# A change to a kernel

A Trainium2 kernel in Tile for eight cores. Each change is traced through the code before it is run; then its result is given, and at the end why.

## The inputs

From the reference program:

~~~python
D_MODEL = 1024
BATCH = 1
SEQ = 2048
DEPTH = 1
EPS = 1e-6
NEG_INF = -1e30
A_HEADS = 8
A_HEAD_DIM = 64
A_WIDTH = A_HEADS * A_HEAD_DIM
DILATED_PATTERNS = ((128, 1), (512, 4), (2048, 16))
A_BLOCK = 64
REL_BUCKETS = 32
REL_MAX_DISTANCE = 1024
B_HEADS = 8
B_Q_LORA = 256
B_KV_LORA = 128
B_QK_NOPE = 64
B_QK_ROPE = 32
B_V_DIM = 64
B_WIDTH = B_HEADS * B_V_DIM
ROPE_THETA = 10000.0
B_Q_BLOCK = 128
MIX_WIDTH = A_WIDTH + B_WIDTH
IN_PROJ_WIDTH = 3 * A_WIDTH + B_Q_LORA + B_KV_LORA + B_QK_ROPE
N_GROUPS = 4
EXPERTS_PER_GROUP = 8
N_EXPERTS = N_GROUPS * EXPERTS_PER_GROUP
TOP_K_IN_GROUP = 2
EXPERT_FF = 256
MOE_BLOCK = 128
kernel_name = "hymba_dilated_mla_hmoe_encoder"
_drawn_inputs = setup_float32
def setup_float32(seed: int = 0) -> dict:
    key = jax.random.key(0)
    ks = jax.random.split(key, 24)
    f32 = jnp.float32
    nrm = lambda k, shape, fan_in: jax.random.normal(k, shape, f32) * (fan_in ** -0.5)
    gain = lambda k, shape: 1.0 + 0.02 * jax.random.normal(k, shape, f32)
    return {
        "x": jax.random.normal(ks[0], (BATCH, SEQ, D_MODEL), f32),
        "g_attn_norm": gain(ks[1], (DEPTH, D_MODEL)),
        "w_in": nrm(ks[2], (DEPTH, D_MODEL, IN_PROJ_WIDTH), D_MODEL),
        "rel_bias": 0.5 * jax.random.normal(ks[3], (REL_BUCKETS, A_HEADS), f32),
        "g_q_latent": gain(ks[4], (DEPTH, B_Q_LORA)),
        "w_q_up": nrm(ks[5], (DEPTH, B_Q_LORA, B_HEADS * (B_QK_NOPE + B_QK_ROPE)), B_Q_LORA),
        "g_kv_latent": gain(ks[6], (DEPTH, B_KV_LORA)),
        "w_kv_up": nrm(ks[7], (DEPTH, B_KV_LORA, B_HEADS * (B_QK_NOPE + B_V_DIM)), B_KV_LORA),
        "g_out_a": gain(ks[8], (DEPTH, A_WIDTH)),
        "g_out_b": gain(ks[9], (DEPTH, B_WIDTH)),
        "w_out": nrm(ks[10], (DEPTH, MIX_WIDTH, D_MODEL), MIX_WIDTH),
        "g_ffn_norm": gain(ks[11], (DEPTH, D_MODEL)),
        "w_router_group": nrm(ks[12], (DEPTH, D_MODEL, N_GROUPS), D_MODEL),
        "b_router_group": 0.01 * jax.random.normal(ks[13], (DEPTH, N_GROUPS), f32),
        "w_router_expert": nrm(ks[14], (DEPTH, D_MODEL, N_EXPERTS), D_MODEL),
        "b_router_expert": 0.01 * jax.random.normal(ks[15], (DEPTH, N_EXPERTS), f32),
        "w_gate": nrm(ks[16], (DEPTH, N_EXPERTS, D_MODEL, EXPERT_FF), D_MODEL),
        "w_up": nrm(ks[17], (DEPTH, N_EXPERTS, D_MODEL, EXPERT_FF), D_MODEL),
        "w_down": nrm(ks[18], (DEPTH, N_EXPERTS, EXPERT_FF, D_MODEL), EXPERT_FF),
        "g_final": gain(ks[19], (D_MODEL,)),
    }
def setup_float32(seed=0):
    import zlib
    import numpy as np
    out = dict(_drawn_inputs(seed))
    spreads = {}
    factors = {'g_q_latent': 3.161,
     'g_out_a': 3.303,
     'g_out_b': 3.027,
     'g_ffn_norm': 2.773,
     'b_router_group': 5.816,
     'b_router_expert': 6.113,
     'g_final': 2.838}
    for name, (base, spread) in spreads.items():
        noise = np.random.default_rng([zlib.crc32(name.encode()), seed]).standard_normal(out[name].shape)
        drawn = base * np.exp(spread * noise) if base else spread * noise
        out[name] = __import__('jax').numpy.asarray(drawn.astype(out[name].dtype))
    for name, factor in factors.items():
        out[name] = (out[name] * factor).astype(out[name].dtype)
    return out
def setup_inputs():
    return {k: jnp.asarray(v).astype(jnp.bfloat16) for k, v in setup_float32(0).items()}
~~~

## The kernel

This version passes the check below. Parts that the changes do not touch are left out, as marked.

~~~python
import math
from contextlib import ExitStack
import ml_dtypes
import numpy as np
import concourse.bass as bass
from concourse import mybir
from concourse import replica_groups as rg
from concourse.bass_isa import ReduceOp
BF = mybir.dt.bfloat16
F32 = mybir.dt.float32
FR = mybir.dt.float32r
HF = mybir.dt.float16
U16 = mybir.dt.uint16
U32 = mybir.dt.uint32
AF = mybir.ActivationFunctionType
ALU = mybir.AluOpType
GROUPS = [list(range(8))]
EPS = 1e-6
CAP = 48
NEG = -1e30
BSHIFT = 12.0
ASHIFT = 4.0
LMIN, LMAX, PMAX, BRANGE = 2.0 ** -6, 2.0 ** 15, 60000.0, 5.0
LMAX_A = PMAX * math.exp(-BRANGE) * 0.99
FORCE = 0.0
COMPUTE = [mybir.EngineType.PE, mybir.EngineType.Activation, mybir.EngineType.DVE, mybir.EngineType.Pool]
PIECES = ((0, 0, 512), (0, 512, 1024), (1, 0, 1024))
RED_MAX = ReduceOp.max
def input_shard_spec():
    ax = ("core_a", "core_b", "hbm")
    return {
        "x": (None, ax, None),
        "rel_bias": (None, ax),
    }
def _bucket(rel):
    half, max_exact = 16, 8
    n = np.abs(rel)
    large = max_exact + (
        np.log(np.maximum(n, 1) / max_exact) / math.log(1024 / max_exact) * (half - max_exact)
    ).astype(np.int32)
    large = np.minimum(large, half - 1)
    return (np.where(rel > 0, half, 0) + np.where(n < max_exact, n, large)).astype(np.int32)
def _tables():
    p = np.arange(128)
    ident = np.eye(128)
    anti = ident[::-1]
    lstrict = (p[:, None] < p[None, :]).astype(np.float32)
    blk = (p[:, None] // 64 == p[None, :] // 64).astype(np.float32)
    dup = np.zeros((128, 128))
    for m in range(64, 128):
# ... lines 51 to 53 left out
    inv = 10000.0 ** (-(np.arange(16, dtype=np.float32) / 16))
    ang = np.arange(2048, dtype=np.float32)[:, None] * inv[None, :]
    cos, sin = np.cos(ang).T, np.sin(ang).T
    cos2, sin2 = np.concatenate([cos, cos]), np.concatenate([sin, sin])
# ... lines 58 to 70 left out
    e = np.arange(32)
    iperm = (np.arange(4)[:, None, None, None] * 384 + np.arange(3)[None, :, None, None] * 16 + np.arange(8)[None, None, :, None] * 48 + np.arange(16)[None, None, None, :])
    io = np.concatenate([e, 48 * (e // 4) + 384 * (e % 4), iperm.reshape(-1)])[None, :]
    return b(bfc), f(cs), b(oh.reshape(33, 1152)), np.ascontiguousarray(io.astype(np.float16))
def kernel(tc, ins, outs):
# ... lines 76 to 81 left out
    vA_d = nc.dram_tensor("vA_dram", [2048, 64], HF)
    u_d = nc.dram_tensor("u_dram", [3, 384], BF)
    out = outs[0]
    V, A, P, T = nc.vector, nc.scalar, nc.gpsimd, nc.tensor
    A.preload_act_table_set("natural_log_exp_and_others")
    pid = nc.sync.partition_id()
    def mm(o, l, r, start, stop, **k):
        return T.matmul(o, lhsT=l, rhs=r, start=start, stop=stop, **k)
    def rsqrt(t, src, scale, eps):
        A.activation(t, src, AF.Ln, scale=scale, bias=eps)
        A.activation(t, t, AF.Exp, scale=-0.5)
    def a2a(pairs, acquire):
        with tc.collective(replica_groups=GROUPS, shared_outs=acquire, sems=1) as cc:
            (r,) = cc.sems
            inc = 0
            for o, i, kw in pairs:
                inc += cc.remote_dma_broadcast_einops(o, i, remote_sem=r, **kw)
            cc.wait_inc(r, inc, acquire=acquire)
    keep = ExitStack()
    kpool = keep.enter_context(tc.sbuf_pool(name="keep", bufs=1))
    flags = kpool.tile([128, 8], F32, name="flags")
    onesf = kpool.tile([128, 1], F32, name="onesf")
    fsum = kpool.tile([1, 1], F32, name="fsum")
    fl1 = kpool.tile([1, 4], F32, name="fl1")
    flall = kpool.tile([1, 8, 4], F32, name="flall")
    fsum2 = kpool.tile([1, 2], F32, name="fsum2")
    fint = kpool.tile([1, 2], mybir.dt.int32, name="fint")
# ... lines 109 to 111 left out
    mhalf = kpool.tile([128, 1], F32, name="mhalf")
    P.memset(mhalf[:], -0.5)
    def run(safe):
        es = ExitStack()
        cpool = es.enter_context(tc.sbuf_pool(name="const", bufs=1))
        x_sb = cpool.tile([128, 2, 1024], BF, name="x_sb")
        xsrc = ins["x"][0].rearrange("(t p) d -> p t d", p=128)
        nc.sync.dma_start(out=x_sb[:, 0, :], in_=xsrc[:, 0, :])
        bfc = cpool.tile([128, 768], BF, name="bfc")
# ... lines 121 to 123 left out
        g19 = cpool.tile([19, 128], BF, name="g19")
        g8 = cpool.tile([8, 128], BF, name="g8")
        nc.scalar.dma_start(out=g8[:], in_=ins["g_attn_norm"][0].rearrange("(k p) -> k p", p=128))
        gT = cpool.tile([128, 19], F32, name="gT")
        eps = cpool.tile([128, 3], F32, name="eps")
# ... lines 129 to 131 left out
        identf = cpool.tile([128, 128], F32, name="identf")
        bfr = cpool.tile([128, 384], FR, name="bfr")
        onesr, blkr, dupr = (bfr[:, i * 128 : (i + 1) * 128] for i in range(3))
        EB = cpool.tile([128, 3, 256], F32, name="EB")
        ecap = cpool.tile([128, 1], F32, name="ecap")
# ... lines 137 to 142 left out
        w_inr = wpool.tile([128, 8, 1952], FR, name="w_inr")
        wq = wpool.tile([128, 2, 768], BF, name="wq")
        wkv = wpool.tile([128, 1024], BF, name="wkv")
        cs = wpool.tile([128, 2, 256], F32, name="cs")
        def load_w(c0, c1, engs):
            ws = wpool.tile([128, 8, c1 - c0], BF, name="ws", tag="ws", bufs=3)
            nc.sync.dma_start(out=ws[:], in_=w_src[:, :, c0:c1])
            for e, k0 in zip(engs, (0, 4)):
                (A.copy if e is A else e.tensor_copy)(w_inr[:, k0 : k0 + 4, c0:c1], ws[:, k0 : k0 + 4, :])
        load_w(1536, 1792, (A, V))
        load_w(1792, 1952, (A, P))
# ... lines 154 to 156 left out
        tp0 = ps1.tile([128, 8], BF, name="tp0", tag="tp", bufs=2)
        T.transpose(tp0[:], g8[:], ident[0:8, 0:8])
        V.tensor_copy(gT[:, 0:8], tp0[:])
        hT = wpool.tile([128, 8, 256], FR, name="hT")
        sqx = wpool.tile([128, 8, 256], FR, name="sqx", tag="sqx")
        rs = wpool.tile([128, 2], F32, name="rs")
        for tt in range(2):
            tp = ps1.tile([128, 8, 128], BF, name="tp", tag="tp", bufs=2)
# ... lines 165 to 176 left out
        for tt in range(2):
            sq = wpool.tile([128, 1024], BF, name="sq", tag="rl", bufs=1)
            A.activation(sq[:], x_sb[:, tt, :], AF.Square, accum_out=rs[:, tt : tt + 1])
        rsqrt(rs[:], rs[:], 1.0 / 1024, eps[:, 0:1])
        prr = ps1.tile([128, 256], F32, name="prr", tag="tp", bufs=2)
        for k in range(8):
            mm(prr[:], onesr, sqx[:, k, :], k == 0, k == 7)
        Rr = wpool.tile([128, 256], F32, name="Rr")
        e2 = wpool.tile([128, 256], F32, name="e2")
        V.tensor_scalar(e2[:], prr[:], scalar1=EPS / 1024, scalar2=EPS * EPS, op0=ALU.mult, op1=ALU.add)
        tp1 = ps1.tile([128, 19], BF, name="tp1", tag="tp", bufs=2)
# ... lines 188 to 190 left out
        wqe = wpool.tile([128, 2, 8, 128], FR, name="wqe", tag="wqe")
        wq4 = wq[:].rearrange("p k (h c) -> p k h c", h=8)
        for kk in range(2):
            P.tensor_copy(wqe[:, kk, :, 0:96], wq4[:, kk])
            P.tensor_scalar(wqe[:, kk, :, 96:112], wq4[:, kk, :, 80:96], scalar1=-1.0, scalar2=None, op0=ALU.mult)
            P.tensor_copy(wqe[:, kk, :, 112:128], wq4[:, kk, :, 64:80])
        wkr = wpool.tile([128, 8, 64], FR, name="wkr")
        P.tensor_copy(wkr[:, :, 0:32], w_inr[:, :, 1920:1952].bitcast(F32))
        P.tensor_scalar(wkr[:, :, 32:48], w_inr[:, :, 1936:1952].bitcast(F32), scalar1=-1.0, scalar2=None, op0=ALU.mult)
        P.tensor_copy(wkr[:, :, 48:64], w_inr[:, :, 1920:1936].bitcast(F32))
        wkvr = wpool.tile([128, 1024], FR, name="wkvr")
        P.tensor_copy(wkvr[:], wkv[:])
        wkv4 = wkvr[:].rearrange("p (h c) -> p h c", h=8)
        pcq = ps1.tile([128, 2, 256], F32, name="pcq", tag="mm", bufs=4)
# ... lines 205 to 207 left out
        pkv = ps1.tile([128, 2, 256], F32, name="pkv", tag="mm", bufs=4)
# ... lines 209 to 212 left out
        sql = wpool.tile([128, 3, 256], FR, name="sql", tag="sql", bufs=1)
        A.activation(sql[:, 0:2, :], pcq[:], AF.Square)
        A.activation(sql[:, 2, :], pkv[:, 0, :], AF.Square)
        pss = ps1.tile([128, 2, 256], F32, name="pss", tag="mm", bufs=4)
# ... lines 217 to 219 left out
        rl = wpool.tile([128, 2, 256], F32, name="rl", tag="rl", bufs=1)
# ... lines 221 to 224 left out
        cqn = wpool.tile([128, 3, 256], FR, name="cqn", tag="cqn", bufs=1)
# ... lines 226 to 229 left out
        krc = wpool.tile([64, 256], FR, name="krc")
        V.tensor_tensor(out=krc[:], in0=pkv[0:64, 1, :], in1=cs[0:64, 1, :], op=ALU.mult)
        pkr = ps1.tile([128, 256], F32, name="pkr", tag="tp", bufs=2)
        mm(pkr[:], dupr[0:64, :], krc[:], True, True)
        kr_sb = wpool.tile([128, 256], FR, name="kr_sb")
        A.copy(kr_sb[64:128, :], pkr[64:128, :])
        qB_sb = wpool.tile([128, 8, 256], FR, name="qB_sb")
        for hp in range(4):
            ps = ps1.tile([128, 2, 256], F32, name="ps", tag="mm", bufs=4)
# ... lines 239 to 242 left out
        kB_sb = wpool.tile([64, 8, 256], FR, name="kB_sb", tag="sqx")
        for hp in range(4):
            ps = ps1.tile([64, 2, 256], F32, name="ps", tag="mm", bufs=4)
# ... lines 246 to 248 left out
        vB_sb = wpool.tile([128, 8, 2, 64], HF, name="vB_sb")
        for tt in range(2):
            ps = ps1.tile([128, 512], F32, name="ps", tag="mm", bufs=4)
# ... lines 252 to 255 left out
        QB = apool.tile([128, 8, 256], FR, name="QB")
        KB = apool.tile([128, 8, 256], FR, name="KB")
        VB = apool.tile([128, 16, 65], HF, name="VB")
# ... lines 259 to 264 left out
        ohb = wpool.tile([33, 1152], BF, name="ohb", tag="cqn", bufs=1)
        nc.scalar.dma_start(out=ohb[:], in_=oh_d[:, :])
        rb = wpool.tile([33, 1], BF, name="rb")
        V.memset(rb[:], 1.0)
        nc.scalar.dma_start(out=rb[0:32, :], in_=ins["rel_bias"][:, :])
        u_sb = wpool.tile([1, 1152], BF, name="u_sb", tag="sql", bufs=1)
        for i in range(3):
            up = ps1.tile([1, 384], F32, name="up", tag="tp", bufs=2)
# ... lines 273 to 275 left out
        hank = wpool.tile([128, 3, 256], BF, name="hank", tag="sql", bufs=1)
        for i in range(3):
            nc.scalar.dma_start(out=hank[:, i, :], in_=bass.AP(u_d, i * 384, [[1, 128], [1, 256]]))
        for i in range(3):
            ep = ps1.tile([128, 256], F32, name="ep", tag="tp", bufs=2)
# ... lines 281 to 283 left out
        V.reciprocal(ecap[:], ecap[:])
        V.tensor_scalar(ecap[:], ecap[:], scalar1=PMAX, scalar2=None, op0=ALU.mult)
        if not safe:
            brow = ps1.tile([1, 32], F32, name="brow", tag="tp", bufs=2)
            mm(brow[:], rb[0:32, :], ident[0:32, 0:32], True, True)
            bmm = wpool.tile([1, 2], F32, name="bmm")
            V.tensor_reduce(out=bmm[:, 0:1], in_=brow[:], axis=mybir.AxisListType.X, op=ALU.max)
            V.tensor_reduce(out=bmm[:, 1:2], in_=brow[:], axis=mybir.AxisListType.X, op=ALU.min)
            V.tensor_tensor(out=bmm[:, 0:1], in0=bmm[:, 0:1], in1=bmm[:, 1:2], op=ALU.subtract)
            V.tensor_scalar(flags[0:1, 5:6], bmm[:, 0:1], scalar1=BRANGE, scalar2=None, op0=ALU.is_le)
        qk_sb = wpool.tile([128, 8, 256], FR, name="qk_sb", tag="wqe")
        for c in range(4):
            ps = ps1.tile([128, 2, 256], F32, name="ps", tag="mm", bufs=4)
# ... lines 297 to 304 left out
        QKA = apool.tile([64, 2, 2560], FR, name="QKA")
# ... lines 306 to 309 left out
        v_sb = wpool.tile([128, 8, 2, 64], HF, name="v_sb")
        for tt in range(2):
            ps = ps1.tile([128, 512], F32, name="ps", tag="mm", bufs=4)
# ... lines 313 to 315 left out
        VA = apool.tile([128, 3, 16, 128], HF, name="VA")
# ... lines 317 to 320 left out
        Vst = apool.tile([128, 2, 1024], HF, name="Vst")
# ... lines 322 to 327 left out
        WG = lw.tile([128, 8, 4, 256], BF, name="WG")
        WU = lw.tile([128, 8, 4, 256], BF, name="WU")
        br_b = lw.tile([128, 40], BF, name="br_b")
        gfi = lw.tile([128, 1024], BF, name="gfi")
        iot = lw.tile([128, 1600], HF, name="iot")
# ... lines 333 to 336 left out
        x1 = mp.tile([128, 2, 1024], F32, name="x1")
        h2b = mp.tile([128, 2, 1024], BF, name="h2b")
        gate = mp.tile([128, 2, 2], F32, name="gate")
        eid = mp.tile([128, 2, 2], F32, name="eid")
        Mk = mp.tile([128, 2, 2, 32], F32, name="Mk")
        Msum = mp.tile([128, 2, 32], BF, name="Msum")
        slot = mp.tile([128, 2, 2], F32, name="slot")
        p5 = ExitStack()
        t5 = p5.enter_context(tc.sbuf_pool(name="t5", bufs=1, reuse_waits="tile"))
        WOr = t5.tile([128, 8, 1024], FR, name="WOr")
        wr_b = t5.tile([128, 8, 36], BF, name="wr_b")
        wr = t5.tile([128, 8, 40], F32, name="wr")
        gff = t5.tile([128, 1024], BF, name="gff")
        M_sb = t5.tile([128, 8, 256], FR, name="M_sb")
        MX = t5.tile([128, 8, 256], FR, name="MX")
# ... lines 352 to 354 left out
        for hh in range(8):
            WO = t5.tile([128, 1024], BF, name="WO", tag=("h2", "h2f")[hh % 2])
            for ab in range(2):
                r0 = ab * 512 + hh * 64
                nc.sync.dma_start(out=WO[ab * 64 : ab * 64 + 64], in_=ins["w_out"][0, r0 : r0 + 64, :])
            P.tensor_scalar(WOr[:, hh, :], WO[:], scalar1=gT[:, 11 + hh : 12 + hh], scalar2=None, op0=ALU.mult)
        nc.sync.dma_start(out=wr_b[:, :, 0:4], in_=ins["w_router_group"][0].rearrange("(k p) c -> p k c", p=128))
        nc.sync.dma_start(out=wr_b[:, :, 4:36], in_=ins["w_router_expert"][0].rearrange("(k p) c -> p k c", p=128))
# ... lines 363 to 367 left out
        def load_experts(q=nc.sync, rank=pid):
            for j in range(4):
                q.dma_start(out=WG[:, :, j, :], in_=ins["w_gate"][0, bass.ds(rank * 4 + j, 1)].rearrange("o (k p) f -> p (o k) f", p=128))
                q.dma_start(out=WU[:, :, j, :], in_=ins["w_up"][0, bass.ds(rank * 4 + j, 1)].rearrange("o (k p) f -> p (o k) f", p=128))
        load_experts()
        P.tensor_scalar(gfi[:], gfi[:], scalar1=32.0, scalar2=None, op0=ALU.mult)
        P.tensor_scalar(gff[:], gff[:], scalar1=32.0, scalar2=None, op0=ALU.mult)
        P.memset(wr[:, :, 4:8], 0.0)
        P.memset(br_b[:, 4:8], -1e30)
        P.tensor_copy(wr[:, :, 0:4], wr_b[:, :, 0:4])
        P.tensor_copy(wr[:, :, 8:40], wr_b[:, :, 4:36])
        zer = ap3.tile([128, 512], BF, name="zer")
        V.memset(zer[:], 0.0)
        jobs = []
        for pi, d in ((0, 1), (1, 4), (2, 16)):
            L = 2048 // d
# ... lines 384 to 388 left out
        groups = []
        while jobs:
            cnt = 1024 // jobs[0][5]
            groups.append(jobs[:cnt])
# ... lines 393 to 395 left out
        def zero(banks):
            for b in banks:
                mm(b[:], zer[:, 0:128], zer[:], True, False, skip_group_check=True)
        def a_scores(grp):
            pi, d, n = grp[0][0], grp[0][1], grp[0][5]
            S = psS.tile([128, 1024], F32, name="S", tag="S")
            for s, (_, _, rr, j, w0, _, L, vt) in enumerate(grp):
                k0 = 256 + rr + d * 128 * j
                q0 = 256 + rr + d * w0
                mm(S[:, s * n : s * n + n], QKA[:, 1, k0 : k0 + d * 127 + 1 : d], QKA[:, 0, q0 : q0 + d * (n - 1) + 1 : d], True, True)
            return S
        def a_values(grp, Pt, acc):
            pi, d, n = grp[0][0], grp[0][1], grp[0][5]
            for s, (_, _, rr, j, w0, _, L, vt) in enumerate(grp):
                lo, hi = max(0, w0), min(L, w0 + n)
                bs = 512 // d
                a = lo
                while a < hi:
                    b2 = min(hi, (a // bs + 1) * bs)
                    bk = a // bs
                    c0 = rr + d * a - 512 * bk
                    mm(acc[bk][:, c0 : c0 + d * (b2 - a - 1) + 1 : d], VA[:, pi, vt, :], Pt[:, s * n + a - w0 : s * n + b2 - w0], False, False, skip_group_check=True)
                    a = b2
        def a_main(acc):
            zero(acc)
            for grp in groups:
                pi, d, n, ns = grp[0][0], grp[0][1], grp[0][5], len(grp)
                S = a_scores(grp)
                Et = ap3.tile([128, 1024], F32, name="Et", tag="Et", bufs=2)
                A.activation(Et[:], S[:], AF.Exp, scale=0.125)
                Pt = ap3.tile([128, 1024], HF, name="Pt", tag="Pt", bufs=3)
                eb = EB[:, pi, :] if d < 16 else EB[:, pi, 64:192]
                V.scalar_tensor_tensor(out=Pt[:].rearrange("p (s n) -> p s n", s=ns), in0=Et[:].rearrange("p (s n) -> p s n", s=ns), scalar=ecap[:], in1=eb.unsqueeze(1).to_broadcast([128, ns, n]), op0=ALU.min, op1=ALU.mult)
                a_values(grp, Pt, acc)
        def a_safe(acc):
            hk = ap3.tile([128, 3, 256], BF, name="hk", tag="Pt", bufs=3)
# ... lines 432 to 434 left out
            S = psS.tile([128, 1024], F32, name="S", tag="S")
            for i in range(3):
                mm(S[:, i * 256 : i * 256 + 256], anti, hk[:, i, :], True, True)
            V.tensor_copy(bias, S[:, 0:768].rearrange("p (i n) -> p i n", i=3))
            V.memset(MXq, -3e38)
            for step in range(2):
                for grp in groups:
                    pi, d, n, ns = grp[0][0], grp[0][1], grp[0][5], len(grp)
                    S = a_scores(grp)
                    Et = ap3.tile([128, 1024], F32, name="Et", tag="Et", bufs=2)
                    eb = bias[:, pi, :] if d < 16 else bias[:, pi, 64:192]
                    V.scalar_tensor_tensor(out=Et[:].rearrange("p (s n) -> p s n", s=ns), in0=S[:].rearrange("p (s n) -> p s n", s=ns), scalar=0.125, in1=eb.unsqueeze(1).to_broadcast([128, ns, n]), op0=ALU.mult, op1=ALU.add)
                    for s, (_, _, rr, j, w0, _, L, vt) in enumerate(grp):
                        lo, hi = max(0, w0), min(L, w0 + n)
                        mq = MXq[:, rr + d * lo : rr + d * (hi - 1) + 1 : d]
                        e = Et[:, s * n + lo - w0 : s * n + hi - w0]
                        if step:
                            V.tensor_tensor(out=e, in0=e, in1=mq, op=ALU.subtract)
                        else:
                            V.tensor_tensor(out=mq, in0=e, in1=mq, op=ALU.max)
                    if step:
                        Pt = ap3.tile([128, 1024], HF, name="Pt", tag="Pt", bufs=3)
                        A.activation(Pt[:], Et[:], AF.Exp)
                        a_values(grp, Pt, acc)
                if not step:
                    for h in range(2):
                        Et = ap3.tile([128, 1024], F32, name="Et", tag="Et", bufs=2)
                        P.partition_all_reduce(Et[:], MXq[:, h * 1024 : h * 1024 + 1024], 128, RED_MAX)
                        V.tensor_copy(MXq[:, h * 1024 : h * 1024 + 1024], Et[:])
                    zero(acc)
        def a_fin(acc):
            chk = t5.tile([64, 3, 4], F32, name="chk", tag="chk")
            for b in (3, 2, 1, 0):
                lr = ap3.tile([64, 512], F32, name="lr", tag="lr", bufs=2)
                A.activation(lr[:], acc[b][64:128, :], AF.Ln, accum_out=chk[:, 0, b : b + 1])
                A.activation(lr[:], lr[:], AF.Exp, scale=-1.0, accum_out=chk[:, 1, b : b + 1])
                V.tensor_tensor(out=M_sb[0:64, b * 2 : b * 2 + 2, :].rearrange("p a b -> p (a b)"), in0=acc[b][0:64, :], in1=lr[:], op=ALU.mult)
                V.tensor_reduce(out=chk[:, 2, b : b + 1], in_=lr[:], axis=mybir.AxisListType.X, op=ALU.min)
            return chk
        KBf = KB[:].rearrange("p r n -> p (r n)")
        sc = 96.0 ** -0.5
        def b_scores(c, kt):
            S = psS.tile([128, 1024], F32, name="S", tag="S")
            for s in range(2):
                mm(S[:, s * 512 : s * 512 + 512], KBf[:, kt * 128 : kt * 128 + 128], QB[:, s * 4 : s * 4 + 4, c * 128 : c * 128 + 128], True, True)
            return S
        def b_values(kt, Pt, ac):
            for i in range(8):
                mm(ac[i // 4][:, (i % 4) * 65 : (i % 4) * 65 + 65], Pt[:, i * 128 : i * 128 + 128], VB[:, kt, :], False, False, skip_group_check=True)
        def b_main(c, ac, filler=None):
            zero(ac)
            for kt in range(16):
                S = b_scores(c, kt)
                Pt = ap3.tile([128, 1024], HF, name="Pt", tag="Pt", bufs=3)
                Et = ap3.tile([128, 1024], F32, name="Et", tag="Et", bufs=2)
                A.activation(Et[:], S[:], AF.Exp, scale=sc, bias=eps[:, 1:2])
                V.tensor_scalar(Pt[:], Et[:], scalar1=PMAX, scalar2=None, op0=ALU.min)
                b_values(kt, Pt, ac)
                if filler is not None and kt > 4 and kt % 2:
                    next(filler, None)
        def b_safe(c, ac):
            v8 = lambda t: t[:].rearrange("p (r n) -> p r n", r=8)
            V.memset(MXh, -3e38)
            for kt in range(16):
                S = b_scores(c, kt)
                V.tensor_tensor(out=MXh, in0=v8(S), in1=MXh, op=ALU.max)
            mi = ap3.tile([128, 1024], F32, name="Et", tag="Et", bufs=2)
            V.tensor_copy(v8(mi), MXh)
            mo = ap3.tile([128, 1024], F32, name="Et", tag="Et", bufs=2)
            P.partition_all_reduce(mo[:], mi[:], 128, RED_MAX)
            V.tensor_copy(MXh, v8(mo))
            zero(ac)
            for kt in range(16):
                S = b_scores(c, kt)
                Et = ap3.tile([128, 1024], F32, name="Et", tag="Et", bufs=2)
                V.tensor_tensor(out=v8(Et), in0=v8(S), in1=MXh, op=ALU.subtract)
                Pt = ap3.tile([128, 1024], HF, name="Pt", tag="Pt", bufs=3)
                A.activation(Pt[:], Et[:], AF.Exp, scale=sc)
                b_values(kt, Pt, ac)
        def b_fin(c, ac, tp_tile):
            sl = slice(c * 128, c * 128 + 128)
            acv = [ac[b][:, 0:260].rearrange("p (i c) -> p i c", c=65) for b in range(2)]
            r8 = t5.tile([128, 3, 2, 4], F32, name="r8", tag="r8", bufs=2)
            for b in range(2):
                V.reciprocal(r8[:, 0, b, :], acv[b][:, :, 64])
            Mn = t5.tile([128, 8, 64], F32, name="Mn", tag="Mn")
            for b in range(2):
                V.tensor_tensor(out=Mn[:, b * 4 : b * 4 + 4, :], in0=acv[b][:, :, 0:64], in1=r8[:, 0, b, :].unsqueeze(2).to_broadcast([128, 4, 64]), op=ALU.mult)
            for b in range(2):
                tb = tp_tile()
                for i in range(4):
                    T.transpose(tb[0:64, i * 128 : i * 128 + 128], Mn[:, b * 4 + i, :], identf[:])
                V.tensor_copy(M_sb[64:128, b * 4 : b * 4 + 4, sl], tb[0:64, :].rearrange("p (i n) -> p i n", i=4))
            return r8
        def b_ok(r8, dst):
            V.tensor_scalar(r8[:, 1], r8[:, 0], scalar1=1.0 / LMIN, scalar2=None, op0=ALU.is_le)
            V.scalar_tensor_tensor(out=r8[:, 2], in0=r8[:, 0], scalar=1.0 / LMAX, in1=r8[:, 1], op0=ALU.is_ge, op1=ALU.mult, accum_out=dst)
        def a_ok(chk, dst):
            V.tensor_scalar(chk[:, 1, :], chk[:, 1, :], scalar1=512.0, scalar2=None, op0=ALU.is_le)
            V.scalar_tensor_tensor(out=chk[:, 1, :], in0=chk[:, 0, :], scalar=1e30, in1=chk[:, 1, :], op0=ALU.is_le, op1=ALU.mult)
            V.scalar_tensor_tensor(out=chk[:, 0, :], in0=chk[:, 2, :], scalar=1.0 / LMAX_A, in1=chk[:, 1, :], op0=ALU.is_ge, op1=ALU.mult, accum_out=dst)
        mkw = dict(rearrange="R p S n -> S p R n")
        def p5_tt(tt):
            sl = slice(tt * 128, tt * 128 + 128)
            MXf = MX[:, :, sl].bitcast(F32)
            sqm = t5.tile([128, 8, 128], FR, name="sqm", tag="sqm", bufs=1)
            V.tensor_tensor(out=sqm[:, 0:5], in0=MXf[:, 0:5], in1=MXf[:, 0:5], op=ALU.mult)
            A.activation(sqm[:, 5:8], MXf[:, 5:8], AF.Square)
            pn = psB.tile([128, 128], F32, name="pn", tag="p5", bufs=2)
            for hh in (5, 6, 7, 0, 1, 2, 3, 4):
                mm(pn[:], blkr, sqm[:, hh, :], hh == 5, hh == 4)
            rn = t5.tile([128, 128], F32, name="rn", tag="rn")
            rsqrt(rn[:], pn[:], 1.0 / 512, eps[:, 0:1])
            mxn = t5.tile([128, 8, 128], FR, name="mxn", tag="mxn")
            for q in range(2):
                hs = slice(q * 4, q * 4 + 4)
                V.tensor_tensor(out=mxn[:, hs], in0=MXf[:, hs], in1=rn[:].unsqueeze(1).to_broadcast([128, 4, 128]), op=ALU.mult)
            yield
            for nn in range(2):
                ns = slice(nn * 512, nn * 512 + 512)
                po = psB.tile([128, 512], F32, name="po", tag="p5", bufs=2)
                for hh in range(8):
                    mm(po[:], mxn[:, hh, :], WOr[:, hh, ns], hh == 0, hh == 7)
                V.tensor_tensor(out=x1[:, tt, ns], in0=po[:], in1=x_sb[:, tt, ns], op=ALU.add)
            yield
            sq5 = t5.tile([128, 1024], BF, name="sq5", tag="sqm", bufs=1)
            ss5 = t5.tile([128, 3], F32, name="ss5", tag="ss5", bufs=2)
            xg = t5.tile([128, 1024], F32, name="xg", tag="h2")
            h2f = t5.tile([128, 8, 128], F32, name="h2f", tag="h2f")
            for nn in range(2):
                ns = slice(nn * 512, nn * 512 + 512)
                V.tensor_tensor(out=xg[:, ns], in0=x1[:, tt, ns], in1=gff[:, ns], op=ALU.mult)
                A.activation(sq5[:, ns], x1[:, tt, ns], AF.Square, accum_out=ss5[:, nn : nn + 1])
                pt = psB.tile([128, 4, 128], F32, name="pt", tag="p5", bufs=2)
                for k in range(4):
                    T.transpose(pt[:, k, :], xg[:, (nn * 4 + k) * 128 : (nn * 4 + k + 1) * 128], identf[:])
                (V.tensor_copy if nn else A.copy)(h2f[:, nn * 4 : nn * 4 + 4, :], pt[:])
            yield
            P.tensor_scalar(ss5[:, 2:3], ss5[:, 0:1], scalar1=ss5[:, 1:2], scalar2=1024 * EPS, op0=ALU.add, op1=ALU.add)
            P.tensor_tensor(out=ss5[:, 2:3], in0=ss5[:, 2:3], in1=mhalf[:], op=ALU.pow)
            pr = psB.tile([128, 40], F32, name="pr", tag="p5", bufs=2)
            for k in range(8):
                mm(pr[:], h2f[:, k, :], wr[:, k, :], k == 0, k == 7)
            A.activation(h2b[:, tt, :], xg[:], AF.Copy, scale=ss5[:, 2:3])
            lg = t5.tile([128, 40], F32, name="lg", tag="lg", bufs=2)
            V.scalar_tensor_tensor(out=lg[:], in0=pr[:], scalar=ss5[:, 2:3], in1=br_b[:], op0=ALU.mult, op1=ALU.add)
            yield
            gm = t5.tile([128, 8], F32, name="gm", tag="gm", bufs=2)
            gi = t5.tile([128, 8], U32, name="gi", tag="gi", bufs=2)
            V.max(gm[:], lg[:, 0:8])
            V.max_index(gi[:], gm[:], lg[:, 0:8])
            sm = t5.tile([128, 8], F32, name="sm", tag="smm", bufs=2)
            V.tensor_copy(sm[:, 2:3], gi[:, 0:1])
            ohg = t5.tile([128, 4], F32, name="ohg", tag="ohg", bufs=2)
            V.tensor_scalar(ohg[:], iota32[:, 0:4], scalar1=sm[:, 2:3], scalar2=-1.0, op0=ALU.is_equal, op1=ALU.add)
            lm = t5.tile([128, 32], F32, name="lm", tag="lm", bufs=2)
            V.scalar_tensor_tensor(out=lm[:].rearrange("p (g e) -> p g e", g=4), in0=ohg[:].unsqueeze(2).to_broadcast([128, 4, 8]), scalar=1e30, in1=lg[:, 8:40].rearrange("p (g e) -> p g e", g=4), op0=ALU.mult, op1=ALU.add)
            em = t5.tile([128, 8], F32, name="em", tag="em", bufs=2)
            ei = t5.tile([128, 8], U32, name="ei", tag="ei", bufs=2)
            V.max(em[:], lm[:])
            V.max_index(ei[:], em[:], lm[:])
            V.tensor_copy(eid[:, tt, :], ei[:, 0:2])
            yield
            V.tensor_tensor(out=Mk[:, tt], in0=iota32.unsqueeze(1).to_broadcast([128, 2, 32]), in1=eid[:, tt, :].unsqueeze(2).to_broadcast([128, 2, 32]), op=ALU.is_equal)
            V.tensor_tensor(out=Msum[:, tt, :], in0=Mk[:, tt, 0, :], in1=Mk[:, tt, 1, :], op=ALU.add)
            pR = psB.tile([128, 32], F32, name="pR", tag="p5", bufs=2)
            mm(pR[:], lstrict, Msum[:, tt, :], True, tt == 0)
            if tt:
                mm(pR[:], ones, Msum[:, 0, :], False, True)
            rk = t5.tile([128, 2, 2, 32], F32, name="rk", tag="rk", bufs=2)
            q = t5.tile([128, 4, 2], F32, name="q", tag="q8", bufs=2)
            V.tensor_tensor(out=rk[:, 0], in0=Mk[:, tt], in1=tabS.unsqueeze(1).to_broadcast([128, 2, 32]), op=ALU.mult)
            V.tensor_reduce(out=q[:, 1, :], in_=rk[:, 0], axis=mybir.AxisListType.X, op=ALU.add)
            V.tensor_tensor(out=rk[:, 1], in0=Mk[:, tt], in1=pR[:].unsqueeze(1).to_broadcast([128, 2, 32]), op=ALU.mult)
            V.tensor_reduce(out=q[:, 0, :], in_=rk[:, 1], axis=mybir.AxisListType.X, op=ALU.add)
            V.tensor_scalar(q[:, 2, :], q[:, 0, :], scalar1=float(CAP), scalar2=4096.0, op0=ALU.is_ge, op1=ALU.mult)
            V.tensor_tensor(out=q[:, 3, :], in0=q[:, 0, :], in1=q[:, 1, :], op=ALU.add)
            V.tensor_tensor(out=slot[:, tt, :], in0=q[:, 3, :], in1=q[:, 2, :], op=ALU.add)
            if not safe:
                P.tensor_tensor(out=flags[:, tt : tt + 1], in0=q[:, 2, 0:1], in1=q[:, 2, 1:2], op=ALU.add)
                P.tensor_scalar(q[:, 2, :], q[:, 0, :], scalar1=2.0 * CAP, scalar2=-4096.0, op0=ALU.is_ge, op1=ALU.mult)
                P.tensor_tensor(out=flags[:, 6 + tt : 7 + tt], in0=q[:, 2, 0:1], in1=q[:, 2, 1:2], op=ALU.add)
            V.tensor_scalar(sm[:, 0:1], gm[:, 0:1], scalar1=-1.0, scalar2=None, op0=ALU.mult)
            eg = t5.tile([128, 4], F32, name="eg", tag="eg", bufs=2)
            A.activation(eg[:], lg[:, 0:4], AF.Exp, bias=sm[:, 0:1], accum_out=sm[:, 1:2])
            V.tensor_tensor(out=sm[:, 3:4], in0=em[:, 1:2], in1=em[:, 0:1], op=ALU.subtract)
            A.activation(sm[:, 4:5], sm[:, 3:4], AF.Exp)
            V.scalar_tensor_tensor(out=sm[:, 5:6], in0=sm[:, 4:5], scalar=1.0, in1=sm[:, 1:2], op0=ALU.add, op1=ALU.mult)
            V.reciprocal(gate[:, tt, 0:1], sm[:, 5:6])
            V.tensor_tensor(out=gate[:, tt, 1:2], in0=gate[:, tt, 0:1], in1=sm[:, 4:5], op=ALU.mult)
        psO_banks = lambda p: [p.tile([128, 512], F32, name="acc", tag="acc", bufs=4) for _ in range(4)]
        tb_tile = lambda: psB.tile([128, 512], F32, name="tb", tag="p5", bufs=2)
        ac_tiles = lambda: [psB.tile([128, 512], F32, name="ac", tag="ac", bufs=2) for _ in range(2)]
        m_pair = lambda c: (MX[64:128, :, c * 128 : c * 128 + 128].bitcast(F32), M_sb[64:128, :, c * 128 : c * 128 + 128].bitcast(F32), mkw)
        m_pairA = (MX[0:64].bitcast(F32), M_sb[0:64].bitcast(F32), mkw)
        if safe:
            pA = ExitStack()
            acc = psO_banks(pA.enter_context(tc.psum_pool(name="psO", bufs=4, reuse_waits="tile")))
            a_safe(acc)
            a_fin(acc)
            pA.close()
            psB = p3.enter_context(tc.psum_pool(name="psB", bufs=1, reuse_waits="tile"))
            for c in range(2):
                ac = ac_tiles()
                b_safe(c, ac)
                b_fin(c, ac, tb_tile)
            a2a([m_pairA, m_pair(0), m_pair(1)], [MX[:]])
            for tt in range(2):
                for _ in p5_tt(tt):
                    pass
        else:
            pB0 = ExitStack()
            psB = pB0.enter_context(tc.psum_pool(name="psB0", bufs=1, reuse_waits="tile"))
            ac = ac_tiles()
            b_main(0, ac)
            b_ok(b_fin(0, ac, tb_tile), flags[:, 2:3])
            a2a([m_pair(0)], [m_pair(0)[0]])
            pB0.close()
            pA = ExitStack()
            acc = psO_banks(pA.enter_context(tc.psum_pool(name="psO", bufs=4, reuse_waits="tile")))
            a_main(acc)
            a_ok(a_fin(acc), flags[0:64, 4:5])
            a2a([m_pairA], [MX[0:64]])
            pA.close()
            psB = p3.enter_context(tc.psum_pool(name="psB", bufs=1, reuse_waits="tile"))
            gen = p5_tt(0)
            ac = ac_tiles()
            b_main(1, ac, gen)
            b_ok(b_fin(1, ac, tb_tile), flags[:, 3:4])
            a2a([m_pair(1)], [m_pair(1)[0]])
            for _ in gen:
                pass
            for _ in p5_tt(1):
                pass
        p3.close()
        p3o.close()
        p5.close()
        if safe:
            mp2 = es.enter_context(tc.sbuf_pool(name="moe2", bufs=1, reuse_waits="tile"))
            act_warm = mp2.tile([128, 1], F32, name="act_warm")
            t7 = es.enter_context(tc.sbuf_pool(name="t7", bufs=1, reuse_waits="tile"))
            p7 = ExitStack()
            ps7 = p7.enter_context(tc.psum_pool(name="ps7", bufs=1, reuse_waits="tile"))
            WDe = mp2.tile([128, 2, 2, 1024], BF, name="WDe")
            hTt = mp2.tile([128, 8, 256], BF, name="hTt")
            ysum = mp2.tile([128, 2, 2, 512], F32, name="ysum")
            accY = lambda tt, nn: ysum[:, tt, nn, :]
            ge = mp2.tile([128, 2, 32], F32, name="ge")
            V.memset(ysum[:], 0.0)
            for tt in range(2):
                V.tensor_scalar(ge[:, tt, :], Mk[:, tt, 0, :], scalar1=gate[:, tt, 0:1], scalar2=None, op0=ALU.mult)
                V.scalar_tensor_tensor(out=ge[:, tt, :], in0=Mk[:, tt, 1, :], scalar=gate[:, tt, 1:2], in1=ge[:, tt, :], op0=ALU.mult, op1=ALU.add)
                for k in range(8):
                    pt = ps7.tile([128, 128], BF, name="pt", tag="dn", bufs=2)
                    T.transpose(pt[:], h2b[:, tt, k * 128 : k * 128 + 128], ident)
                    V.tensor_copy(hTt[:, k, tt * 128 : tt * 128 + 128], pt[:])
            for e in range(32):
                nc.sync.dma_start(out=WG[:, :, e % 4, :], in_=ins["w_gate"][0, e].rearrange("(k p) f -> p k f", p=128))
                nc.sync.dma_start(out=WU[:, :, e % 4, :], in_=ins["w_up"][0, e].rearrange("(k p) f -> p k f", p=128))
                nc.sync.dma_start(out=WDe[:, e % 2], in_=ins["w_down"][0, e].rearrange("(f p) n -> p f n", p=128))
                act = t7.tile([128, 2, 256], BF, name="act", tag="act", bufs=2)
                for f in range(2):
                    pg = ps7.tile([128, 256], F32, name="pg", tag="pg", bufs=2)
                    pu = ps7.tile([128, 256], F32, name="pu", tag="pu", bufs=2)
                    for w, o in ((WG, pg), (WU, pu)):
                        for k in range(8):
                            mm(o[:], w[:, k, e % 4, f * 128 : f * 128 + 128], hTt[:, k, :], k == 0, k == 7)
                    sg = t7.tile([128, 256], F32, name="sg", tag="sg", bufs=2)
                    A.activation(sg[:], pg[:], AF.Silu)
                    V.tensor_tensor(out=act[:, f, :], in0=sg[:], in1=pu[:], op=ALU.mult)
                for tt in range(2):
                    for nn in range(2):
                        py = ps7.tile([128, 512], F32, name="py", tag="dn", bufs=2)
                        for f in range(2):
                            mm(py[:], act[:, f, tt * 128 : tt * 128 + 128], WDe[:, e % 2, f, nn * 512 : nn * 512 + 512], f == 0, f == 1)
                        V.scalar_tensor_tensor(out=accY(tt, nn), in0=py[:], scalar=ge[:, tt, e : e + 1], in1=accY(tt, nn), op0=ALU.mult, op1=ALU.add)
        else:
            mp2 = es.enter_context(tc.sbuf_pool(name="moe2", bufs=1, reuse_waits="tile"))
            act_warm = mp2.tile([128, 1], F32, name="act_warm")
            WD = mp2.tile([128, 2, 4, 1024], BF, name="WD")
            gate2 = mp2.tile([128, 4], F32, name="gate2")
            OH = mp2.tile([128, 2, 2, 4, 384], BF, name="OH")
            G = mp2.tile([128, 2, 4, 384], BF, name="G")
            C = mp2.tile([128, 4, 3, 256], BF, name="C")
            xs = mp2.tile([128, 4, 8, 8, 48], BF, name="xs")
            xr = mp2.tile([128, 4, 8, 8, 48], BF, name="xr")
            yr = xs[:].rearrange("p j a b c -> p j (a b c)").rearrange("p j (c n) -> p j c n", c=3)
            t7 = es.enter_context(tc.sbuf_pool(name="t7", bufs=1, reuse_waits="tile"))
            p7 = ExitStack()
            ps7 = p7.enter_context(tc.psum_pool(name="ps7", bufs=1, reuse_waits="tile"))
            A.activation(act_warm[:], eps[:, 0:1], AF.Silu)
            pf = ps7.tile([1, 8], F32, name="pf", tag="dn", bufs=2)
            mm(pf[:], onesf[:], flags[:], True, True)
            V.tensor_reduce(out=fsum[:], in_=pf[:, 2:8], axis=mybir.AxisListType.X, op=ALU.add)
            V.tensor_reduce(out=fl1[:, 1:2], in_=pf[:, 0:2], axis=mybir.AxisListType.X, op=ALU.add)
            V.tensor_scalar(fl1[:, 0:1], fsum[:], scalar1=2048.0 + 256 + 1 + FORCE, scalar2=None, op0=ALU.is_ge)
            def moe_pass(sl_, q=nc.sync, me=pid):
                for j in range(4):
                    for tt in range(2):
                        for kk in range(2):
                            V.tensor_scalar(OH[:, tt, kk, j, :], iotaS[:, j, :], scalar1=sl_[:, tt, kk : kk + 1], scalar2=None, op0=ALU.is_equal)
                        V.tensor_tensor(out=G[:, tt, j, :], in0=OH[:, tt, 0, j, :], in1=OH[:, tt, 1, j, :], op=ALU.add)
                    for k in range(8):
                        pd = ps7.tile([128, 384], F32, name="pd", **(dict(tag="acc", bufs=4) if k % 3 else dict(tag="dn", bufs=2)))
# ... lines 739 to 746 left out
                accs = [[ps7.tile([128, 512], F32, name="acc", tag="acc", bufs=4) for _ in range(2)] for _ in range(2)]
                accY = lambda tt, nn: accs[tt][nn][:]
                def combine(j):
                    for tt in range(2):
                        for nn in range(2):
                            for c in range(3):
                                mm(accY(tt, nn), C[:, j, c, tt * 128 : tt * 128 + 128], yr[:, j, c, nn * 512 : nn * 512 + 512], j + c == 0, j + c == 5)
                for j in range(4):
                    act = t7.tile([128, 2, 384], BF, name="act", tag="act", bufs=2)
                    for f in range(2):
                        pg = ps7.tile([128, 8, 48], F32, name="pg", tag="pg")
                        pu = ps7.tile([128, 8, 48], F32, name="pu", tag="pu")
# ... lines 759 to 762 left out
                        sg = t7.tile([128, 8, 48], F32, name="sg", tag="sg", bufs=2)
                        A.activation(sg[:], pg[:], AF.Silu)
                        V.tensor_tensor(out=act[:, f, :].rearrange("p (c r s) -> p r c s", c=3, r=8), in0=sg[:].rearrange("p r (c s) -> p r c s", c=3), in1=pu[:].rearrange("p r (c s) -> p r c s", c=3), op=ALU.mult)
                    ys = t7.tile([128, 3, 1024], BF, name="ys", tag="ys", bufs=2)
                    for c in range(3):
                        for nn in range(2):
                            py = ps7.tile([128, 512], F32, name="py", tag="dn", bufs=2)
# ... lines 770 to 776 left out
                    for c in range(3):
                        pc = ps7.tile([128, 2, 128], BF, name="pc", tag="dn", bufs=2)
# ... lines 779 to 788 left out
        def final(accY, q=nc.sync, me=pid):
            oalls = [w[:].rearrange("p k j f -> p k (j f)") for w in (WG, WU)]
            with tc.collective(replica_groups=GROUPS, shared_outs=oalls + [flall[:]], sems=len(PIECES) + 1) as cc:
                finc = cc.remote_dma_broadcast_einops(flall[:], fl1[:], remote_sem=cc.sems[len(PIECES)], repeat="R p n -> S p R n")
                obs = []
                for tt in range(2):
                    sq8 = t8.tile([128, 1024], BF, name="sq8", tag="sq8")
                    ss8 = t8.tile([128, 3], F32, name="ss8", tag="ss8", bufs=2)
# ... lines 797 to 802 left out
                    ob = t8.tile([128, 1024], BF, name="ob", tag="ob", bufs=2)
# ... lines 804 to 821 left out
        final(accY)
        if not safe:
            V.tensor_reduce(out=fsum2[:], in_=flall[:, :, 0:2].rearrange("p r n -> p n r"), axis=mybir.AxisListType.X, op=ALU.add)
            V.tensor_copy(fint[:], fsum2[:])
            n_over = nc.values_load(fint[0:1, 1:2], engines=COMPUTE, min_val=0, max_val=1 << 26)
            with tc.If(n_over > 0):
                me = nc.gpsimd.partition_id()
                V.tensor_scalar(slot[:], slot[:], scalar1=-4096.0 - CAP, scalar2=None, op0=ALU.add)
                load_experts(nc.gpsimd, me)
                final(moe_pass(slot, nc.gpsimd, me), nc.gpsimd, me)
# ... lines 832 to 840 left out
~~~

## The check

Each version is built for the chip and then run in the instruction-level simulator with its race detector on. The run must end, and the outputs must be finite and agree with the reference within bounds. A version can fail by a data race, a semaphore race, a deadlock, NaN or inf, wrong values, a read of memory that it has not written, or a refusal by the build. The simulator fills memory that was never written with NaN and refuses most reads of bytes that still belong to an earlier tile. Tile gives a tile its slot at its first write; tiles of one tag take their slots in the order in which the code first writes them, while other ready work may be reordered; a deadlock over slots is found when the kernel is built.

## Change 1, to the kernel above

~~~diff
--- before.py
+++ after.py
@@ -490,8 +490,8 @@
                 A.activation(Et[:], S[:], AF.Exp, scale=sc, bias=eps[:, 1:2])
                 V.tensor_scalar(Pt[:], Et[:], scalar1=PMAX, scalar2=None, op0=ALU.min)
                 b_values(kt, Pt, ac)
-                if filler is not None and kt > 4 and kt % 2:
-                    next(filler, None)
+                if filler is not None:
+                    filler(kt)
         def b_safe(c, ac):
             v8 = lambda t: t[:].rearrange("p (r n) -> p r n", r=8)
             V.memset(MXh, -3e38)
@@ -535,12 +535,13 @@
             V.scalar_tensor_tensor(out=chk[:, 0, :], in0=chk[:, 2, :], scalar=1.0 / LMAX_A, in1=chk[:, 1, :], op0=ALU.is_ge, op1=ALU.mult, accum_out=dst)
         mkw = dict(rearrange="R p S n -> S p R n")
         def p5_tt(tt):
+            pt_tag = ("p5", "ac")[tt]
             sl = slice(tt * 128, tt * 128 + 128)
             MXf = MX[:, :, sl].bitcast(F32)
             sqm = t5.tile([128, 8, 128], FR, name="sqm", tag="sqm", bufs=1)
             V.tensor_tensor(out=sqm[:, 0:5], in0=MXf[:, 0:5], in1=MXf[:, 0:5], op=ALU.mult)
             A.activation(sqm[:, 5:8], MXf[:, 5:8], AF.Square)
-            pn = psB.tile([128, 128], F32, name="pn", tag="p5", bufs=2)
+            pn = psB.tile([128, 128], F32, name="pn", tag=pt_tag, bufs=2)
             for hh in (5, 6, 7, 0, 1, 2, 3, 4):
                 mm(pn[:], blkr, sqm[:, hh, :], hh == 5, hh == 4)
             rn = t5.tile([128, 128], F32, name="rn", tag="rn")
@@ -552,7 +553,7 @@
             yield
             for nn in range(2):
                 ns = slice(nn * 512, nn * 512 + 512)
-                po = psB.tile([128, 512], F32, name="po", tag="p5", bufs=2)
+                po = psB.tile([128, 512], F32, name="po", tag=pt_tag, bufs=2)
                 for hh in range(8):
                     mm(po[:], mxn[:, hh, :], WOr[:, hh, ns], hh == 0, hh == 7)
                 V.tensor_tensor(out=x1[:, tt, ns], in0=po[:], in1=x_sb[:, tt, ns], op=ALU.add)
@@ -565,14 +566,14 @@
                 ns = slice(nn * 512, nn * 512 + 512)
                 V.tensor_tensor(out=xg[:, ns], in0=x1[:, tt, ns], in1=gff[:, ns], op=ALU.mult)
                 A.activation(sq5[:, ns], x1[:, tt, ns], AF.Square, accum_out=ss5[:, nn : nn + 1])
-                pt = psB.tile([128, 4, 128], F32, name="pt", tag="p5", bufs=2)
+                pt = psB.tile([128, 4, 128], F32, name="pt", tag=pt_tag, bufs=2)
                 for k in range(4):
                     T.transpose(pt[:, k, :], xg[:, (nn * 4 + k) * 128 : (nn * 4 + k + 1) * 128], identf[:])
                 (V.tensor_copy if nn else A.copy)(h2f[:, nn * 4 : nn * 4 + 4, :], pt[:])
             yield
             P.tensor_scalar(ss5[:, 2:3], ss5[:, 0:1], scalar1=ss5[:, 1:2], scalar2=1024 * EPS, op0=ALU.add, op1=ALU.add)
             P.tensor_tensor(out=ss5[:, 2:3], in0=ss5[:, 2:3], in1=mhalf[:], op=ALU.pow)
-            pr = psB.tile([128, 40], F32, name="pr", tag="p5", bufs=2)
+            pr = psB.tile([128, 40], F32, name="pr", tag=pt_tag, bufs=2)
             for k in range(8):
                 mm(pr[:], h2f[:, k, :], wr[:, k, :], k == 0, k == 7)
             A.activation(h2b[:, tt, :], xg[:], AF.Copy, scale=ss5[:, 2:3])
@@ -597,7 +598,7 @@
             yield
             V.tensor_tensor(out=Mk[:, tt], in0=iota32.unsqueeze(1).to_broadcast([128, 2, 32]), in1=eid[:, tt, :].unsqueeze(2).to_broadcast([128, 2, 32]), op=ALU.is_equal)
             V.tensor_tensor(out=Msum[:, tt, :], in0=Mk[:, tt, 0, :], in1=Mk[:, tt, 1, :], op=ALU.add)
-            pR = psB.tile([128, 32], F32, name="pR", tag="p5", bufs=2)
+            pR = psB.tile([128, 32], F32, name="pR", tag=pt_tag, bufs=2)
             mm(pR[:], lstrict, Msum[:, tt, :], True, tt == 0)
             if tt:
                 mm(pR[:], ones, Msum[:, 0, :], False, True)
@@ -657,15 +658,15 @@
             a2a([m_pairA], [MX[0:64]])
             pA.close()
             psB = p3.enter_context(tc.psum_pool(name="psB", bufs=1, reuse_waits="tile"))
-            gen = p5_tt(0)
             ac = ac_tiles()
-            b_main(1, ac, gen)
+            b_main(1, ac)
             b_ok(b_fin(1, ac, tb_tile), flags[:, 3:4])
             a2a([m_pair(1)], [m_pair(1)[0]])
-            for _ in gen:
-                pass
-            for _ in p5_tt(1):
-                pass
+            gens = [p5_tt(0), p5_tt(1)]
+            next(gens[0])
+            next(gens[0])
+            while gens:
+                gens = [g for g in gens if next(g, 1) is None]
         p3.close()
         p3o.close()
         p5.close()
~~~

### Trace

1. The diff, hunk by hunk.
 - `b_main`: the guard `kt > 4 and kt % 2` with `next(filler, None)` becomes `filler(kt)` whenever a filler is given. No buffer is touched.
 - `p5_tt` gets `pt_tag = ("p5", "ac")[tt]`. The PSUM tiles `pn`, `po`, `pt`, `pr` and `pR` take that tag, so tt=0 uses "p5" and tt=1 uses "ac", each with bufs=2.
 - Main branch: `gen` is no longer made before `b_main(1, ...)`. After `a2a([m_pair(1)], ...)` two generators run interleaved, the first two segments ahead. SBUF tags shared by both: sqm, rn, mxn, h2, h2f (one slot each) and ss5, lg, gm, gi, smm, ohg, lm, em, ei, rk, q8, eg (two slots each).

2. Filler. The calls are `b_main(0, ac)` and `b_main(1, ac)`. `filler` is None in both, so `filler(kt)` is never reached. `b_main` needs nothing from the generators, because it writes only `ac`, `S`, `Et` and `Pt`.

3. Generator order by hand. `p5_tt` has five yields, hence six segments: s0 ends after `mxn`, s1 after `x1`, s2 after `h2f`, s3 after `lg`, s4 after `eid`, and s5 runs to the end.
 - Two `next(gens[0])` calls run g0.s0 and g0.s1.
 - Trip 1: g0.s2, g1.s0. Trip 2: g0.s3, g1.s1. Trip 3: g0.s4, g1.s2. Trip 4: g0.s5, g1.s3. Trip 5: g1.s4. Trip 6: g1.s5.
 - `next(g, 1) is None` is true for a bare `yield`, and false when exhaustion returns 1. In trip 4 g0 drops out, in trip 6 g1 does, and the list is then empty. All twelve segments are traced once and the loop ends.

4. One-slot tags: does any later tile of a tag have its first write traced before the earlier tile's last reader? That would be a slot cycle.
 - sqm: the sequence is g0.`sqm` (s0, last read by the `pn` matmuls in s0), g0.`sq5` (s2, written as the Square output and not used elsewhere), g1.`sqm` (trip 1, after g0.s2), g1.`sq5` (trip 3). Each user is finished before the next is written. Had g1 started level with g0, the order would have been different, but even there s0 holds all uses of `sqm`.
 - rn: written and read inside s0 in both generators.
 - mxn: g0 writes it in s0 and `mm(po[:], mxn[:, hh, :], ...)` reads it in s1. g1 first writes it in trip 1, after g0.s1, which the two leading `next` calls ensure. This is the tag that would have cycled without at least one lead.
 - h2 (`xg`): g0 writes in s2, and its last reader is `A.activation(h2b[:, tt, :], xg[:], AF.Copy, ...)` in s3, trip 2. g1 first writes in s2, trip 3. The order is closed by the two-segment lead.
 - h2f: g0 writes in s2 and the `pr` matmuls read in s3, trip 2. g1 writes in trip 3.
 In every case the release lies wholly earlier in code than the next first write, so no wait points backwards.

5. Two-slot tags. ss5: one tile per generator, two in all, so there is no reuse while both live. lg lives from s3 to s5, again one per generator. gm, gi, smm, ohg, lm, em, ei, rk, q8 and eg likewise have one tile per generator. Before them only the same tags' earlier users could hold a slot, and none are printed in the main branch. r8 and chk belong to `b_fin` and `a_fin`, whose uses end in `b_ok` and `a_ok`, before the generators.

6. PSUM tag "ac" for g1. The slots hold `ac[0]` and `ac[1]`, [128, 512] F32, which is one bank each. Their last reads are in `b_fin(1, ...)`: the reciprocals and the `Mn` products. `pn` of g1 comes later in code and takes a freed slot. g1's ring in s0 to s5 is pn, po, po, pt, pt, pr, pR. Each is evacuated in the same segment that fills it, for instance `pr` by the `lg` op before the yield. No "ac" tile is carried across a yield, nor is any "p5" tile of g0, and by step 4 no evacuation waits for a slot whose release is traced later, so neither ring can hold a slot hostage. No new bank is asked for: both tags already had bufs=2 in that pool, and the tiles are no larger than 2 KiB per partition.

7. Accumulation bits in those banks. `ac` was built by `zero` (start=True) followed by start=False matmuls. The Trainium skill's PSUM page says a first matmul clears the bits of its bank in the written quadrants and overwrites. `pn`, `po`, `pr` and `pR` each begin with start True: for `pn` at `hh == 5`, the first in its list; for `pR` through `mm(pR[:], lstrict, ..., True, tt == 0)`. Could g0's groups clear g1's bits midway? They sit in different tags, hence different banks, and each group is issued whole inside a segment anyway. Stale bits from attention cannot leak in.

8. Bank conflicts. With tag "ac" a VectorE read of one tile and TensorE writes of the next are in separate banks or ordered by the slot release. Both `pt` evacuations go through Tile's tracking as well.

9. Data between generators. g1.s5 reads `Msum[:, 0, :]`, written in g0.s5. g0.s5 is trip 4, g1.s5 trip 6, so the writer is traced first and the dependency is a plain read after write. `Mk`, `eid`, `slot`, `gate`, `h2b`, `x1` and `flags[:, tt]` are split by tt, so the two generators touch disjoint slices.

10. MX reads against the collectives. g0 reads `MX[:, :, 0:128]`: partitions 64 to 127 came with `m_pair(0)`, 0 to 63 with `m_pairA`, both acquired earlier. g1 reads `MX[:, :, 128:256]`, whose upper half comes with `a2a([m_pair(1)], [m_pair(1)[0]])`, traced before both generators. g0 moved later, past that a2a, so its reads have no remote writer left to meet; those remote writes land in columns 128 to 255 of the upper half. No wait was removed: `cc.wait_inc` stays with each a2a.

11. Name binding and the other paths. `psB` is resolved when a segment runs, which is after its reassignment to the p3 pool, so both tags are drawn from the live pool. `p3.close()` follows the while loop. In the safe branch `p5_tt(tt)` runs serially; tt=1 takes "ac" in a pool where `ac_tiles()` already declared it with bufs=2, and the two `b_fin` calls are done. `pt_tag` does not collide with the local `pt`.

12. Arithmetic. Every operation, operand and engine inside `p5_tt` is as before; only tags and trace order differ. `x1`, the router logits and the slots therefore get the same values. No SBUF tile grew and no operand is new.

13. Weighing. The riskiest new access is g1's first write of the single-slot `xg`/`h2f`, which must follow g0.s3's reads; the two leading `next(gens[0])` calls put those reads one trip earlier. Next comes `mxn`, closed by the same lines, and the "ac" slots, closed by `b_fin` finishing before the generators start. No fault remains on the printed lines, so the forecast is that the version passes.

Verdict before the run: it passes the check (chance of passing: 93 in 100).

### Result

The version passed the check.

## Why change 1 passed

A near version deadlocked:

~~~text
concourse.bass_interp.DeadlockException: Deadlock detected!
Tile h2f_1521 (needed by I-1529, InstTensorCopy from kernel.py::571) is waiting for a slot of tag 'h2f' (without tag= or offset=, a tile's tag is its name) of pool 't5' (bufs=1); all of that tag's slots are held by h2f_1501.
Tile pr_1540 (needed by I-1541, InstMatmult from kernel.py::89) is waiting for a slot of tag 'p5' of pool 'psB' (bufs=2); all of that tag's slots are held by pt_1524, pt_1532.
If the tiles on a line above must be live at the same time, raise bufs= for their tag or give some of them another tag.
[cut]
~~~

From that version to this one (the hunks that bear on the fault; 4 others are left out):

~~~diff
--- before.py
+++ after.py
@@ -536,4 +536,5 @@
         mkw = dict(rearrange="R p S n -> S p R n")
         def p5_tt(tt):
+            pt_tag = ("p5", "ac")[tt]
             sl = slice(tt * 128, tt * 128 + 128)
             MXf = MX[:, :, sl].bitcast(F32)
@@ -566,5 +567,5 @@
                 V.tensor_tensor(out=xg[:, ns], in0=x1[:, tt, ns], in1=gff[:, ns], op=ALU.mult)
                 A.activation(sq5[:, ns], x1[:, tt, ns], AF.Square, accum_out=ss5[:, nn : nn + 1])
-                pt = psB.tile([128, 4, 128], F32, name="pt", tag="p5", bufs=2)
+                pt = psB.tile([128, 4, 128], F32, name="pt", tag=pt_tag, bufs=2)
                 for k in range(4):
                     T.transpose(pt[:, k, :], xg[:, (nn * 4 + k) * 128 : (nn * 4 + k + 1) * 128], identf[:])
@@ -573,5 +574,5 @@
             P.tensor_scalar(ss5[:, 2:3], ss5[:, 0:1], scalar1=ss5[:, 1:2], scalar2=1024 * EPS, op0=ALU.add, op1=ALU.add)
             P.tensor_tensor(out=ss5[:, 2:3], in0=ss5[:, 2:3], in1=mhalf[:], op=ALU.pow)
-            pr = psB.tile([128, 40], F32, name="pr", tag="p5", bufs=2)
+            pr = psB.tile([128, 40], F32, name="pr", tag=pt_tag, bufs=2)
             for k in range(8):
                 mm(pr[:], h2f[:, k, :], wr[:, k, :], k == 0, k == 7)
@@ -663,4 +664,6 @@
             a2a([m_pair(1)], [m_pair(1)[0]])
             gens = [p5_tt(0), p5_tt(1)]
+            next(gens[0])
+            next(gens[0])
             while gens:
                 gens = [g for g in gens if next(g, 1) is None]
~~~

The easiest break was the one-slot `h2f` tile shared by two interleaved generators. `next(gens[0])`, issued twice, keeps it right: token tile 0's `pr` matmuls, the last readers of its `h2f`, are traced in trip 2, and token tile 1's first `h2f` write in trip 3.

The near version starts both generators level, so tile 1's third segment is traced before tile 0's fourth. Its message shows the cycle. `h2f_1521` waits for `h2f_1501`. That is freed only after the `pr` matmuls, but `pr_1540` waits for a "p5" slot. Its two slots are held by `pt_1524` and `pt_1532`. By their numbers, after `h2f_1521` and before `pr_1540`, these are tile 1's transposes, whose evacuation writes `h2f_1521`.

The rule comes from the message and the code: a slot wait becomes a deadlock when the release needs a slot of another tag whose slots are all held by tiles that wait on the same write.

This version cuts that ring twice. The lead puts tile 0's `pr` ahead of tile 1's `pt`, and `pt_tag = ("p5", "ac")[tt]` keeps tile 1's `pt` out of the "p5" slots. Either alone looks sufficient for this ring; not run. The "ac" slots are free by then, because `b_fin(1, ac, tb_tile)` has made their last reads.

On a chip. No chip run of this version is shown, and a pass in the simulator leaves that open.

The trace in hindsight. The forecast was right. Step 4 decided it, through `h2f` and the two leading `next` calls, with step 6 closing the PSUM slots.

Step 4 is false on `mxn`: "This is the tag that would have cycled without at least one lead." Tile 1's `mxn` would wait for tile 0's `po` matmuls, but those two `po` tiles need only slots freed by `pn` tiles, whose readers depend on neither, so that wait ends. The printed message names `h2f` and "p5" instead. Its test, "That would be a slot cycle", is too strong: the reader must be blocked too.

Step 10 gives a wrong reason in "g0 moved later, past that a2a, so its reads have no remote writer left to meet". `cc.wait_inc` here holds no engine; it binds later accesses to the acquired buffer, here columns 128 to 255 of the upper half. Remote writes of `m_pair(1)` may therefore still be arriving while tile 0 reads. Those reads are safe because their columns, 0 to 127, are disjoint from these writes and were acquired by the earlier exchanges.

The pass settles the open doubts on slot order, "ac" reuse and the later `MX` reads, for this check.

To carry over. When two generators sharing one-slot tags are interleaved, check that each tile's last reader is traced before the other's first write, and where it is not, whether that reader is itself blocked behind the same write, for instance because it needs a slot of another tag (a PSUM slot here) held by a tile that waits on that write.
